# A change to a kernel

A Trainium2 kernel in Tile. Each change is traced through the code before it is run; then its result is given, and at the end why.

## The inputs

From the reference program:

~~~python
D_MODEL = 2048
BATCH = 1
SEQ = 512
DEPTH = 1
ML_HEADS = 8
ML_QK_DIM = D_MODEL // 2 // ML_HEADS
ML_V_DIM = D_MODEL // ML_HEADS
ML_QK_WIDTH = ML_HEADS * ML_QK_DIM
ML_WIDTH = ML_HEADS * ML_V_DIM
GATE_SOFTCAP = 15.0
DN_HEADS = 16
DN_HEAD_DIM = D_MODEL // DN_HEADS
DN_WIDTH = DN_HEADS * DN_HEAD_DIM
CONV_WIDTH = 4
CHUNK = 64
NORM_EPS = 1e-6
IN_SIZES = (ML_QK_WIDTH, ML_QK_WIDTH, ML_WIDTH, ML_WIDTH, ML_WIDTH, ML_HEADS, ML_HEADS,
            3 * DN_WIDTH, DN_WIDTH, DN_HEADS, DN_HEADS,
            D_MODEL, D_MODEL)
IN_DIM = sum(IN_SIZES)
OUT_DIM = ML_WIDTH + DN_WIDTH
kernel_name = "hybrid_mlstm_gdn_gated_merge"
_drawn_inputs = setup_inputs
def setup_inputs(seed: int = 0) -> dict:
    key = jax.random.key(seed)
    ks = jax.random.split(key, 13)
    x = jax.random.normal(ks[0], (BATCH, SEQ, D_MODEL), jnp.float32)
    norm_w = 1.0 + 0.05 * jax.random.normal(ks[1], (DEPTH, D_MODEL), jnp.float32)
    w_in = jax.random.normal(ks[2], (DEPTH, D_MODEL, IN_DIM), jnp.float32) * D_MODEL ** -0.5
    ml_i_bias = 0.1 * jax.random.normal(ks[3], (DEPTH, ML_HEADS), jnp.float32)
    ml_f_bias = 3.0 + 0.5 * jax.random.normal(ks[4], (DEPTH, ML_HEADS), jnp.float32)
    ml_norm_w = 1.0 + 0.05 * jax.random.normal(ks[5], (DEPTH, ML_WIDTH), jnp.float32)
    dn_conv_w = jax.random.normal(ks[6], (DEPTH, CONV_WIDTH, 3 * DN_WIDTH), jnp.float32) * CONV_WIDTH ** -0.5
    dn_a_log = jnp.log(jax.random.uniform(ks[7], (DEPTH, DN_HEADS), jnp.float32, 1.0, 16.0))
    dt = jnp.exp(jax.random.uniform(ks[8], (DEPTH, DN_HEADS), jnp.float32,
                                    math.log(1e-3), math.log(1e-1)))
    dn_dt_bias = dt + jnp.log(-jnp.expm1(-dt))
    dn_norm_w = 1.0 + 0.05 * jax.random.normal(ks[9], (DEPTH, DN_HEAD_DIM), jnp.float32)
    w_out = jax.random.normal(ks[10], (DEPTH, OUT_DIM, D_MODEL), jnp.float32) * OUT_DIM ** -0.5
    final_norm_w = 1.0 + 0.05 * jax.random.normal(ks[11], (D_MODEL,), jnp.float32)
    return {"x": x, "norm_w": norm_w, "w_in": w_in, "ml_i_bias": ml_i_bias,
            "ml_f_bias": ml_f_bias, "ml_norm_w": ml_norm_w, "dn_conv_w": dn_conv_w,
            "dn_a_log": dn_a_log, "dn_dt_bias": dn_dt_bias, "dn_norm_w": dn_norm_w,
            "w_out": w_out, "final_norm_w": final_norm_w}
def setup_inputs(seed=0):
    import zlib
    import numpy as np
    out = dict(_drawn_inputs(seed))
    spreads = {}
    factors = {'ml_i_bias': 64.0, 'ml_norm_w': 8.0, 'dn_norm_w': 4.613}
    for name, (base, spread) in spreads.items():
        noise = np.random.default_rng([zlib.crc32(name.encode()), seed]).standard_normal(out[name].shape)
        drawn = base * np.exp(spread * noise) if base else spread * noise
        out[name] = __import__('jax').numpy.asarray(drawn.astype(out[name].dtype))
    for name, factor in factors.items():
        out[name] = (out[name] * factor).astype(out[name].dtype)
    return out
~~~

## The kernel

This version passes the check below. Parts that the changes do not touch are left out, as marked.

~~~python
from contextlib import ExitStack
import concourse.bass as bass
import concourse.tile as tile
from concourse import mybir
from concourse.masks import make_identity
from concourse._compat import with_exitstack
F32 = mybir.dt.float32
F32R = mybir.dt.float32r
AF = mybir.ActivationFunctionType
ALU = mybir.AluOpType
PSUM = bass.MemoryType.PSUM
DRAM = bass.MemoryType.DRAM
P = 128
S = 512
NC = S // P
D = 2048
KT = D // P
NB = 256
KP = 2
NO = 512
NRAW, NSPL = 4, 4
RAHEAD, SAHEAD = 4, 3
PRIO = 1500
# ... lines 24 to 30 stand in the diff
ML_Q, ML_K, ML_V, ML_O, ML_Z = 0, 1024, 2048, 4096, 6144
ML_I = 8192
DN_Q, DN_K, DN_V, DN_Z = 8208, 10256, 12304, 14352
DN_B = 16400
# ... lines 35 to 40 stand in the diff
def hybrid_block(
    ctx: ExitStack,
    tc: tile.TileContext,
    x: bass.AP,
    norm_w: bass.AP,
    w_in: bass.AP,
    ml_i_bias: bass.AP,
    ml_f_bias: bass.AP,
    ml_norm_w: bass.AP,
    dn_conv_w: bass.AP,
    dn_a_log: bass.AP,
    dn_dt_bias: bass.AP,
    dn_norm_w: bass.AP,
    w_out: bass.AP,
    final_norm_w: bass.AP,
    out: bass.AP,
):
    nc = tc.nc
# ... lines 59 to 69 stand in the diff
    G.memset(ones2, 1.0)
    convc = cp.tile([P, 192], F32, tag="convc", name="convc")
    normc = cp.tile([P, 33], F32, tag="normc", name="normc")
    bia = cp.tile([P, 96], F32, tag="bia", name="bia")
    def load_params(tp, psp):
        nr = tp.tile([33, P], F32, tag="prow", name="nrow")
        nc.sync.dma_start(nr[0:16, :], norm_w.rearrange("(a p) -> a p", p=P))
        nc.sync.dma_start(nr[16:32, :], ml_norm_w.rearrange("(a p) -> a p", p=P))
# ... lines 78 to 80 left out
        for i in range(2):
            cr = tp.tile([96, P], F32, tag="crow", name=f"crow{i}", bufs=2)
            nc.sync.dma_start(cr, cv[i * 96:(i + 1) * 96, :])
            crs.append(cr)
        o = 0
        for ap, n in ((ml_i_bias, MLH), (ml_f_bias, MLH), (dn_a_log, DNH), (dn_dt_bias, DNH)):
            nc.sync.dma_start(bia[:, o:o + n], ap.partition_broadcast(P))
            o += n
        pt = psp.tile([P, 512], F32, tag="wk", name="pprm")
        T.transpose(pt[:, 0:33], nr, ident[0:33, 0:33])
        for i in range(2):
            T.transpose(pt[:, 64 + 96 * i:160 + 96 * i], crs[i], ident[0:96, 0:96])
        V.tensor_copy(normc[:, 0:16], pt[:, 0:16])
        V.tensor_scalar(out=normc[:, 16:32], in0=pt[:, 16:32], scalar1=0.25, scalar2=None, op0=ALU.mult)
        V.tensor_scalar(out=normc[:, 32:33], in0=pt[:, 32:33], scalar1=0.5, scalar2=None, op0=ALU.mult)
        V.tensor_scalar(out=convc, in0=pt[:, 64:256], scalar1=0.5, scalar2=None, op0=ALU.mult)
    def split_hi(hi, src):
# ... lines 98 to 136 stand in the diff
    def next_w(kind, c, k):
# ... lines 138 to 146 stand in the diff
        return tc.high_priority(offset=level * PRIO)
    clock = {"t": 0}
    active = []
    def start(gen, wait=0):
        active.append([gen, clock["t"] + wait])
    def tick():
        clock["t"] += 1
        for r in list(active):
            if r[1] <= clock["t"]:
                try:
                    r[1] = clock["t"] + (next(r[0]) or 2)
                except StopIteration:
# ... lines 159 to 201 stand in the diff
        return ps
    def proj_wide(col0, ps):
# ... lines 204 to 215 stand in the diff
    xts = []
    for c in range(NC):
        xt = p0.tile([P, D], F32, tag=f"x{c}", name=f"xt{c}")
        for i in range(2):
            nc.sync.dma_start(xt[:, i * HD:(i + 1) * HD], x[c * P:(c + 1) * P, i * HD:(i + 1) * HD])
        xts.append(xt)
    load_params(p0, psw)
    for _ in range(2):
        load_raw()
    wg = p0.tile([P, KT, 48], F32, tag="wg", name="wg")
    wgp = p0.tile([P, KT, 112], F32R, tag="wgp", name="wgp")
    wgh, wgl = wgp[:, :, 0:48], wgp[:, :, 64:112]
    G.memset(wgp[:, :, 48:64].bitcast(F32), 0.0)
    nc.sync.dma_start(wg[:, :, 0:16], w_in[:, ML_I:ML_I + 16].rearrange("(k p) n -> p k n", p=P))
    nc.sync.dma_start(wg[:, :, 16:48], w_in[:, DN_B:DN_B + 32].rearrange("(k p) n -> p k n", p=P))
    ss = p0.tile([P, NC, 2], F32, tag="ss", name="ss")
    rs = p0.tile([P, NC], F32, tag="rs", name="rs")
    mhalf = cp.tile([P, NC], F32, tag="mhalf", name="mhalf")
    G.memset(mhalf, -0.5)
    half = cp.tile([P, 2, NC], F32, tag="half", name="half")
    G.memset(half, 0.5)
    for c in range(NC):
        xt = xts[c]
        jk = p0.tile([P, HD], F32, tag="jk", name="jk", bufs=2)
        A.activation(jk, xt[:, 0:HD], AF.Square, accum_out=ss[:, c, 0:1])
        jv = p0.tile([P, HD], F32, tag="jv", name="jv", bufs=2)
        V.scalar_tensor_tensor(out=jv, in0=xt[:, HD:D], scalar=1.0, in1=xt[:, HD:D], op0=ALU.mult, op1=ALU.mult,
                               accum_out=ss[:, c, 1:2])
        V.tensor_tensor(out=rs[:, c:c + 1], in0=ss[:, c, 0:1], in1=ss[:, c, 1:2], op=ALU.add)
        V.tensor_scalar(out=rs[:, c:c + 1], in0=rs[:, c:c + 1], scalar1=1.0 / D, scalar2=EPS,
                        op0=ALU.mult, op1=ALU.add)
        G.tensor_tensor(out=rs[:, c:c + 1], in0=rs[:, c:c + 1], in1=mhalf[:, c:c + 1], op=ALU.pow)
# ... lines 248 to 281 stand in the diff
    emcol = cp.tile([P, NC, MLH], F32, tag="emcol", name="emcol")
    ngam = cp.tile([P, NC, DNH], F32, tag="ngam", name="ngam")
# ... lines 284 to 289 stand in the diff
        sml = wk.tile([P, 10, NC, 24], F32, tag="big", name="sml", bufs=2)
        gt = wk.tile([P, NC, 48], F32, tag="big", name="gt", bufs=2)
        V.tensor_copy(gt, pgt[:, :, 0:48])
        V.tensor_tensor(out=gt, in0=gt, in1=pgt[:, :, 64:112], op=ALU.add)
        tb = sml[:, 0, :, 0:16]
        A.activation(tb, gt[:, :, 16:32], AF.Tanh, scale=0.5)
        V.tensor_scalar(out=beta, in0=tb, scalar1=0.5, scalar2=0.5, op0=ALU.mult, op1=ALU.add)
        cf = sml[:, 1, :, 0:16]
        V.tensor_tensor(out=cf, in0=gt[:, :, 0:16], in1=bia[:, 0:16].unsqueeze(1).to_broadcast([P, NC, 16]), op=ALU.add)
        A.activation(cf, cf, AF.Tanh, scale=1.0 / CAP)
        y, e, z, z2, sr, sp = (sml[:, i] for i in range(2, 8))
        V.tensor_scalar(out=y[:, :, 0:8], in0=cf[:, :, 8:16], scalar1=-CAP, scalar2=None, op0=ALU.mult)
        V.tensor_tensor(out=y[:, :, 8:24], in0=gt[:, :, 32:48], in1=bia[:, 32:48].unsqueeze(1).to_broadcast([P, NC, 16]), op=ALU.add)
        V.tensor_scalar(out=cf[:, :, 0:8], in0=cf[:, :, 0:8], scalar1=CAP, scalar2=None, op0=ALU.mult)
        V.scalar_tensor_tensor(out=e, in0=y, scalar=-1.0, in1=y, op0=ALU.mult, op1=ALU.max)
        A.activation(e, e, AF.Exp, scale=-1.0)
        V.tensor_scalar(out=z, in0=e, scalar1=2.0, scalar2=None, op0=ALU.add)
        V.reciprocal(z, z)
        V.tensor_tensor(out=z, in0=z, in1=e, op=ALU.mult)
        V.tensor_tensor(out=z2, in0=z, in1=z, op=ALU.mult)
        V.tensor_scalar(out=sr, in0=z2, scalar1=2.0 / 17.0, scalar2=2.0 / 15.0, op0=ALU.mult, op1=ALU.add)
        for n in (13, 11, 9, 7, 5, 3, 1):
            V.tensor_tensor(out=sr, in0=sr, in1=z2, op=ALU.mult)
            V.tensor_scalar(out=sr, in0=sr, scalar1=2.0 / n, scalar2=None, op0=ALU.add)
        V.tensor_tensor(out=sr, in0=sr, in1=z, op=ALU.mult)
        V.scalar_tensor_tensor(out=sp, in0=y, scalar=0.0, in1=sr, op0=ALU.max, op1=ALU.add)
        V.tensor_scalar(out=sp[:, :, 0:8], in0=sp[:, :, 0:8], scalar1=-1.0, scalar2=None, op0=ALU.mult)
        ea = sml[:, 8, 0, 0:16]
        A.activation(ea, bia[:, 16:32], AF.Exp)
        V.scalar_tensor_tensor(out=sp[:, :, 8:24], in0=sp[:, :, 8:24], scalar=-1.0,
                               in1=ea.unsqueeze(1).to_broadcast([P, NC, 16]), op0=ALU.mult, op1=ALU.mult)
        yield 10
        pri = psw.tile([P, S], F32, tag="wk", name="pri")
        prf = psw.tile([P, S], F32, tag="wk", name="prf")
        prg = pso.tile([P, S], F32, tag="o", name="prg")
        for c in range(NC):
            tsl = slice(c * P, (c + 1) * P)
            T.transpose(pri[0:MLH, tsl], cf[:, c, 0:8], ident)
# ... lines 328 to 330 left out
            return wk.tile([n, S], F32, tag=tag, name=name, bufs=2 if tag == "dm" else 4)
# ... lines 332 to 339 left out
        V.tensor_tensor_scan(out=gam, data0=msk, data1=gr, initial=0.0, op0=ALU.mult, op1=ALU.add)
        nc.scalar.dma_start(rows_d[16:32, :], gam)
        V.tensor_tensor_scan(out=br, data0=msk[0:MLH, :], data1=fr, initial=0.0, op0=ALU.mult, op1=ALU.add)
        V.tensor_tensor_scan(out=mr, data0=fr, data1=ir, initial=0.0, op0=ALU.add, op1=ALU.max)
        nr, iw, ar, er = row(MLH, "nr", "ke"), row(MLH, "iw", "vn"), row(MLH, "ar", "vn"), row(MLH, "er", "vn")
        V.tensor_tensor(out=nr, in0=br, in1=mr, op=ALU.subtract)
        V.tensor_tensor(out=ar, in0=ir, in1=br, op=ALU.subtract)
        A.activation(er, mr, AF.Exp, scale=-1.0)
# ... lines 348 to 353 left out
        pc = psw.tile([P, NC, 32], F32, tag="wk", name="pc")
        for c in range(NC):
            tsl = slice(c * P, (c + 1) * P)
            T.transpose(pc[:, c, 16:32], gam[:, tsl], ident[0:DNH, 0:DNH])
            T.transpose(pc[:, c, 0:8], ar[:, tsl], ident[0:MLH, 0:MLH])
            T.transpose(pc[:, c, 8:16], er[:, tsl], ident[0:MLH, 0:MLH])
        A.activation(negeg, pc[:, :, 16:32], AF.Exp)
        V.tensor_scalar(out=ngam, in0=pc[:, :, 16:32], scalar1=-1.0, scalar2=None, op0=ALU.mult)
        V.tensor_scalar(out=negeg, in0=negeg, scalar1=-1.0, scalar2=None, op0=ALU.mult)
# ... lines 363 to 366 left out
    for i in range(NYP):
        t = wk.tile([P, S + 3], F32, tag=f"yp{i}", name=f"yp{i}", bufs=1)
        G.memset(t[:, 0:3], 0.0)
        yps.append(t)
    for i in range(NTB):
        t = wk.tile([P, NC, P], F32, tag=f"tb{i}", name=f"tb{i}", bufs=1)
        G.memset(t, 0.0)
        tbs.append(t)
        t = wk.tile([64, NC, 64], F32, tag=f"ta{i}", name=f"ta{i}", bufs=1)
        G.memset(t, 0.0)
        tas.append(t)
    cnt = {"yp": 0, "tb": 0}
    def row_bcast(r, name):
        t = wk.tile([P, NC, P], F32, tag="rb", name=name, bufs=3)
        nc.sync.dma_start(t.rearrange("p c t -> p (c t)"), rows_d[r, :].partition_broadcast(P))
        return t
    def bc(col, n):
        return col.unsqueeze(2).to_broadcast([P, NC, n])
    def conv_silu(ps, ct, dst):
        yp = yps[cnt["yp"] % NYP]
        cnt["yp"] += 1
        with urgent():
            A.copy(yp[:, 3:S + 3], ps)
        V.tensor_scalar(out=dst, in0=yp[:, 3:S + 3], scalar1=convc[:, 144 + ct:145 + ct], scalar2=None, op0=ALU.mult)
        for j in (2, 1, 0):
            V.scalar_tensor_tensor(out=dst, in0=yp[:, j:j + S], scalar=convc[:, 48 * j + ct:48 * j + ct + 1], in1=dst,
                                   op0=ALU.mult, op1=ALU.add)
# ... lines 394 to 406 stand in the diff
            with urgent():
                A.activation(jk, pk[:, c, :], AF.Square, accum_out=dst[:, c:c + 1])
    def dn_front_k(hs, kq, u):
        for j in range(2):
            h = hs[j]
            rb = row_bcast(16 + h, "gb")
            dm = wk.tile([P, NC, P], F32, tag="dm", name="dm")
            G.affine_select(out=dm, in_=rb, pattern=[[0, NC], [1, P]], channel_multiplier=-1, base=0,
                            compare_op=ALU.is_ge, fill=-1e30)
            A.activation(rb, rb, AF.Exp)
            ge = wk.tile([P, NC], F32, tag="ge", name="ge", bufs=4)
            V.tensor_copy(ge, rb[:, :, P - 1])
            for c in range(NC):
                A.activation(dm[:, c, :], dm[:, c, :], AF.Exp, bias=ngam[:, c, h:h + 1])
            u["dm"].append((dm, rb, ge))
        nk = wk.tile([P, 2, NC], F32, tag="nk", name="nk")
        cs = wk.tile([P, 2, NC], F32, tag="cs", name="cs")
        for j in range(2):
            pk = psw.tile([P, NC, P], F32, tag="wk", name="pkt")
            for c in range(NC):
                T.transpose(pk[:, c, :], kq[j][:, 0, c * P:(c + 1) * P], ident)
            token_norms(pk, nk[:, j, :])
            ke = wk.tile([P, NC, P], F32, tag="ke", name="ke", bufs=4)
            with urgent():
                A.copy(ke, pk)
            u["ke"].append(ke)
            yield 1
        V.tensor_scalar(out=nk, in0=nk, scalar1=EPS, scalar2=None, op0=ALU.add)
        V.reciprocal(cs, nk)
        for j in range(2):
            V.tensor_tensor(out=cs[:, j, :], in0=cs[:, j, :], in1=beta[:, :, hs[j]], op=ALU.mult)
        u["nk"] = nk
        for j in range(2):
            dm, eg, ge = u["dm"][j]
            G.tensor_tensor(out=dm, in0=dm, in1=bc(cs[:, j, :], P), op=ALU.mult)
            ke = u["ke"][j]
            G.tensor_tensor(out=ke, in0=ke, in1=bc(dm[:, :, P - 1], P), op=ALU.mult)
        G.tensor_tensor(out=nk, in0=nk, in1=half, op=ALU.pow)
        yield 3
        ld = dr.tile([2 * NC, 4, BS, BS], F32, tag="ld", name="ld", bufs=2)
        for j in range(2):
            aq = wk.tile([P, NC, 2, P], F32, tag="aq", name="aq", bufs=4)
            u["aq"].append(aq)
            pk = psw.tile([P, NC, P], F32, tag="wk", name="pk")
            for c in range(NC):
                tsl = slice(c * P, (c + 1) * P)
                T.matmul(pk[:, c, :], kq[j][:, 0, tsl], kq[j][:, 0, tsl], start=True, stop=True)
            with urgent():
                V.tensor_tensor(out=aq[:, :, 0, :], in0=pk, in1=u["dm"][j][0], op=ALU.mult)
# ... lines 456 to 485 left out
    def dn_front_q(hs, kq, u):
        qe = wk.tile([P, 2, NC], F32, tag="qe", name="qe")
        for j in range(2):
            pk = psw.tile([P, NC, P], F32, tag="wk", name="pqt")
# ... lines 490 to 493 left out
        V.tensor_scalar(out=qe, in0=qe, scalar1=EPS, scalar2=EPS * P, op0=ALU.add, op1=ALU.mult)
        u["qe"] = qe
        for j in range(2):
            pk = psw.tile([P, NC, P], F32, tag="wk", name="pqk")
            for c in range(NC):
                tsl = slice(c * P, (c + 1) * P)
# ... lines 500 to 507 left out
    def dn_back(j, hs, kq, u):
        h = hs[j]
        aq, qt, ke, ge = u["aq"][j], u["qt"][j], u["ke"][j], u["dm"][j][2]
        nk, qe = u["nk"], u["qe"]
        pv = psw.tile([P, NC, P], F32, tag="wk", name="pvt")
# ... lines 513 to 528 left out
        p1 = psw.tile([P, NC, BS], F32, tag="wk", name="p1")
# ... lines 530 to 539 left out
        p2 = psw.tile([P, 2, NC, BS], F32, tag="wk", name="p2")
# ... lines 541 to 552 left out
        p3 = psw.tile([P, NC, 64], F32, tag="wk", name="p3")
# ... lines 554 to 559 left out
        p4 = psw.tile([P, NC, 64], F32, tag="wk", name="p4")
# ... lines 561 to 568 left out
        for c in range(NC):
            tsl = slice(c * P, (c + 1) * P)
# ... lines 571 to 573 left out
                pr = psw.tile([P, P], F32, tag="wk", name="pr")
# ... lines 575 to 581 left out
            pw = psw.tile([P, P], F32, tag="wk", name="pw")
# ... lines 583 to 588 left out
                pst = psw.tile([P, P], F32, tag="wk", name="pst")
# ... lines 590 to 597 left out
            T.matmul(po[:, c, :], aq[:, c, 1, :], w, start=(st is None), stop=True)
            if c < NC - 1:
                st = sn
                yield 2
        jk = wk.tile([P, P], F32, tag="jk", name="jk", bufs=1)
        for c in range(NC):
            with urgent():
                A.activation(jk, po[:, c, :], AF.Square, accum_out=ssq[:, c:c + 1])
        with urgent():
            V.scalar_tensor_tensor(out=ssq, in0=ssq, scalar=1.0 / P, in1=qe[:, j, :], op0=ALU.mult, op1=ALU.add)
        rsd = wk.tile([P, NC], F32, tag="rsd", name="rsd")
        G.tensor_tensor(out=rsd, in0=ssq, in1=mhalf, op=ALU.pow)
        os_ = wk.tile([P, NC, P], F32, tag="os", name="os")
        with urgent():
            V.tensor_tensor(out=os_, in0=po, in1=bc(rsd, P), op=ALU.mult)
        yield 7
        pt = psw.tile([P, S], F32, tag="wk", name="pot")
        for c in range(NC):
            T.transpose(pt[:, c * P:(c + 1) * P], os_[:, c, :], ident)
        ht = u["g"][j]
        with urgent():
            V.scalar_tensor_tensor(out=ht, in0=pt, scalar=normc[:, 32:33], in1=ht, op0=ALU.mult, op1=ALU.mult)
        nc.sync.dma_start(h_d[KT + h], ht)
    def dn_unit(p):
        hs = (2 * p, 2 * p + 1)
        dcol = p * NB
        u = {"aq": [], "qt": [], "ke": [], "vt": [], "g": [], "dm": []}
        kq = [wk.tile([P, 2, S], F32, tag="kq", name=f"kq{h}", bufs=4) for h in hs]
        ps = proj_cm(DN_K + dcol)
        for j in range(2):
            conv_silu(ps[j], 16 + hs[j], kq[j][:, 0, :])
        start(dn_front_k(hs, kq, u), KWAIT)
        ps = proj_cm(DN_Q + dcol)
        for j in range(2):
            conv_silu(ps[j], hs[j], kq[j][:, 1, :])
        start(dn_front_q(hs, kq, u), QWAIT)
        ps = proj_cm(DN_V + dcol)
        for j in range(2):
# ... lines 636 to 648 stand in the diff
        rb = row_bcast(h, "nrb")
        iwb = row_bcast(8 + h, "iwb")
        em = wk.tile([P, NC, P], F32, tag="dm", name="em")
        G.affine_select(out=em, in_=rb, pattern=[[0, NC], [1, P]], channel_multiplier=-1, base=0,
                        compare_op=ALU.is_ge, fill=-1e30)
        for c in range(NC):
            A.activation(em[:, c, :], em[:, c, :], AF.Exp, bias=acol[:, c, h:h + 1])
        yield 4
        psc = psw.tile([P, NC, P], F32, tag="wk", name="psc")
        for c in range(NC):
            tsl = slice(c * P, (c + 1) * P)
            T.matmul(psc[:, c, :], kT[:, tsl], qT[:, tsl], start=True, stop=True)
        w = wk.tile([P, NC, P], F32, tag="vn", name="wm", bufs=4)
        with urgent():
            V.tensor_tensor(out=w, in0=psc, in1=em, op=ALU.mult)
        we = wk.tile([P, NC], F32, tag="we", name="we")
        G.tensor_copy(we, em[:, :, P - 1])
        de = wk.tile([P, NC], F32, tag="de", name="de")
        G.tensor_copy(de, iwb[:, :, P - 1])
        qi = qT.rearrange("p (c t) -> p c t", t=P)
        G.tensor_tensor(out=qi, in0=qi, in1=iwb, op=ALU.mult)
        u["em"].append((w, we, de, qi))
    def ml_rec(j, hs, kq, u):
        h = hs[j]
        v1 = u["v1"][j]
        kT = kq[j][:, 0, :]
        w, we, de, qi = u["em"][j]
        pk = psw.tile([P, NC, P], F32, tag="wk", name="mpk")
# ... lines 677 to 679 left out
        with urgent():
            V.tensor_tensor(out=kw, in0=pk, in1=bc(we, P), op=ALU.mult)
        yield 2
        hm = [wk.tile([P, NC, P], F32, tag="os", name="hm") for _ in range(2)]
        c1 = None
        for c in range(NC):
# ... lines 686 to 690 left out
            if c < NC - 1:
                pcs = psw.tile([P, NB + 1], F32, tag="wk", name="pcs")
                T.matmul(pcs, kw[:, c, :], v1[:, c, :], start=True, stop=True)
                cn = wk.tile([P, NB + 1], F32, tag="c1", name="c1")
                with urgent():
                    if c1 is None:
                        V.tensor_copy(cn, pcs)
                    else:
                        V.scalar_tensor_tensor(out=cn, in0=c1, scalar=de[:, c:c + 1], in1=pcs,
                                               op0=ALU.mult, op1=ALU.add)
                c1 = cn
            jk = wk.tile([P, NB], F32, tag="jk", name="mjk", bufs=1)
            sm = wk.tile([P, 4], F32, tag="sm", name="sm", bufs=4)
            with urgent():
                A.activation(jk, pn[:, 0:NB], AF.Square, accum_out=sm[:, 0:1])
                V.tensor_copy(sm[:, 1:2], pn[:, NB:NB + 1])
# ... lines 707 to 711 left out
                V.scalar_tensor_tensor(out=sm[:, 2:3], in0=sm[:, 0:1], scalar=1.0 / NB, in1=sm[:, 2:3],
                                       op0=ALU.mult, op1=ALU.add)
                G.tensor_tensor(out=sm[:, 3:4], in0=sm[:, 2:3], in1=mhalf[:, 0:1], op=ALU.pow)
# ... lines 715 to 717 left out
            yield 4 if c < NC - 1 else 7
        u["hm"][j] = hm
    def ml_fin(j, hs, u):
        h = hs[j]
        hm = u["hm"][j]
        for i in range(2):
            pt = psw.tile([P, S], F32, tag="wk", name="mpt")
            for c in range(NC):
                T.transpose(pt[:, c * P:(c + 1) * P], hm[i][:, c, :], ident)
            kt = 2 * h + i
            ht = u["g"][j][i]
            with urgent():
                V.scalar_tensor_tensor(out=ht, in0=pt, scalar=normc[:, 16 + kt:17 + kt], in1=ht,
                                       op0=ALU.mult, op1=ALU.mult)
            nc.sync.dma_start(h_d[kt], ht)
            yield 2
    def ml_both(hs, kq, u):
        for j in range(2):
            yield from ml_prep(j, hs, kq, u)
# ... lines 737 to 749 stand in the diff
        ps = proj_cm(ML_K + qcol)
        for j in range(2):
            with urgent():
# ... lines 753 to 767 stand in the diff
        for j in range(2):
            v1 = wk.tile([P, NC, NB + 1], F32, tag="aq", name="v1", bufs=4)
            G.memset(v1[:, :, NB:NB + 1], 1.0)
            u["v1"].append(v1)
        for c in range(NC):
            for j in range(2):
                with urgent():
                    A.copy(u["v1"][j][:, c, 0:NB], ps[c][:, j * NB:(j + 1) * NB])
        start(ml_both(hs, kq, u), 1)
    start(gates())
    for i, (kind, p) in enumerate(UNITS):
# ... lines 779 to 785 stand in the diff
        hl[base] = pool.tile([P, KT * S + (120 if base else 0)], F32R, tag="hl", name=f"hl{base}")[:, 0:KT * S].rearrange("p (k s) -> p k s", s=S)
        for k in range(KT):
            raw = wp.tile([P, S], F32, tag="wr", name="hr")
            nc.sync.dma_start(raw, h_d[base + k])
            split_hi(hh[base][:, k, :], raw)
            split_lo(hl[base][:, k, :], raw, hh[base][:, k, :])
            yield step
    def load_x(hf):
        for c in range(NC):
            for i in range(2):
                nc.sync.dma_start(hf[:, c, i * HD:(i + 1) * HD], x[c * P:(c + 1) * P, i * HD:(i + 1) * HD])
                yield 6
    h1s = ctx.enter_context(ExitStack())
    closed = False
    for b in range(GNARROW + (2 * D - GNARROW * NB) // NO):
        if b < GNARROW:
            ps = proj_tm(GATE + b * NB)
            for i in range(2):
                tg = wp.tile([P, 2, NB], F32, tag="tg", name="tgs", bufs=3)
                with urgent():
                    A.activation(tg, ps[i], AF.Tanh, scale=0.5)
                nc.sync.dma_start(tg_d[2 * i:2 * i + 2, :, b * NB:(b + 1) * NB].rearrange("c p n -> p c n"), tg)
        else:
            g0 = GNARROW * NB + (b - GNARROW) * NO
            ps = [pool.tile([P, NO], F32, tag=t, name="pg4") for pool, t in banks[(b - GNARROW + 1) % 2]]
            proj_wide(GATE + g0, ps)
            for c in range(NC):
                tg = wp.tile([P, NO], F32, tag="tg", name="tgw", bufs=3)
                with urgent():
                    A.activation(tg, ps[c], AF.Tanh, scale=0.5)
                nc.sync.dma_start(tg_d[c, :, g0:g0 + NO], tg)
        if not active and not closed:
            closed = True
            wks.close()
            h1p = h1s.enter_context(tc.tile_pool(name="h1p", bufs=1))
            start(load_h(h1p, 0, 6))
            bp = h1s.enter_context(tc.tile_pool(name="bp", bufs=1))
# ... lines 823 to 836 left out
    for nb in range(D // NO):
        nsl = slice(nb * NO, (nb + 1) * NO)
        for br in range(2):
            base = br * KT
            ps = [pool.tile([P, NO], F32, tag=t, name="py") for pool, t in banks[1 - br]]
            tgs = []
            for c in range(NC):
                pool, t = (wp, "tg") if br == 0 or c == 3 else (bp, "tgb")
                tg = pool.tile([P, NO], F32, tag=t, name="tgl", bufs=3)
                nc.sync.dma_start(tg, tg_d[c, :, br * D + nb * NO:br * D + (nb + 1) * NO])
                tgs.append(tg)
            def products(kt, c, hi, lo):
                tsl = slice(c * P, (c + 1) * P)
# ... lines 850 to 863 left out
            for c in range(NC):
                tg = tgs[c]
# ... lines 866 to 874 left out
        V.reduce_sum(out=rf[:, c:c + 1], in_=ssf[:, c, :], axis=mybir.AxisListType.X)
        V.tensor_scalar(out=rf[:, c:c + 1], in0=rf[:, c:c + 1], scalar1=1.0 / D, scalar2=EPS,
                        op0=ALU.mult, op1=ALU.add)
        G.tensor_tensor(out=rf[:, c:c + 1], in0=rf[:, c:c + 1], in1=mhalf[:, 0:1], op=ALU.pow)
        A.mul(hf[:, c, 0:HD], hf[:, c, 0:HD], rf[:, c:c + 1])
        nc.sync.dma_start(out[c * P:(c + 1) * P, 0:HD], hf[:, c, 0:HD])
        V.tensor_scalar(out=hf[:, c, HD:D - NO], in0=hf[:, c, HD:D - NO], scalar1=rf[:, c:c + 1], scalar2=None, op0=ALU.mult)
        V.scalar_tensor_tensor(out=hf[:, c, D - NO:D], in0=hf[:, c, D - NO:D], scalar=rf[:, c:c + 1], in1=fw[:, D - NO:D],
                               op0=ALU.mult, op1=ALU.mult)
# ... lines 884 to 886 left out
def kernel(**inputs):
# ... lines 888 to 892 left out
    for name in _INS:
# ... lines 894 to 897 left out
        args.append(nc.dram_tensor(f"in_{name}_dram", a.shape, mybir.dt.from_np(a.dtype), kind="ExternalInput").ap())
# ... lines 899 to 903 left out
~~~

## The check

Each version is built for the chip and then run in the instruction-level simulator with its race detector on. The run must end, and the outputs must be finite and agree with the reference within bounds. A version can fail by a data race, a semaphore race, a deadlock, NaN or inf, wrong values, a read of memory that it has not written, or a refusal by the build. The simulator fills memory that was never written with NaN and refuses most reads of bytes that still belong to an earlier tile. Tile gives a tile its slot at its first write; tiles of one tag take their slots in the order in which the code first writes them, while other ready work may be reordered; a deadlock over slots is found when the kernel is built.

## Change 1, to the kernel above

~~~diff
--- before.py
+++ after.py
@@ -24,7 +24,7 @@
 GNARROW = 4
 GLAG = 3
 KLAST = 4
-KWAIT, QWAIT = 4, 8
+KWAIT, QWAIT, BWAIT = 4, 8, 20
 EPS = 1e-6
 CAP = 15.0
 MLH, DNH = 8, 16
@@ -35,6 +35,12 @@
 GATE = 16432
 BS = 32
 NSYS = 32
+KP8 = KT // 2
+ZBLOCKS = [("z", DN_Z + p * NB, KT + 2 * p) for p in range(DNH // 2)]
+for _h in range(MLH):
+    ZBLOCKS += [("mz", ML_Z + _h * NB, 2 * _h), ("mo", ML_O + _h * NB, 2 * _h)]
+NPLAIN = 2
+NRAW8, NSPL8 = 3, 4
 UNITS = [("m", 0), ("d", 0), ("d", 1), ("m", 1), ("d", 2), ("d", 3),
          ("m", 2), ("d", 4), ("d", 5), ("m", 3), ("d", 6), ("d", 7)]
 @with_exitstack
@@ -59,11 +65,11 @@
     ctx.enter_context(tc.manual_schedule(engines={mybir.EngineType.PE}))
     V, A, G, T = nc.vector, nc.scalar, nc.gpsimd, nc.tensor
     cp = ctx.enter_context(tc.tile_pool(name="cp", bufs=1))
-    wp = ctx.enter_context(tc.tile_pool(name="wp", bufs=4))
     dr = ctx.enter_context(tc.tile_pool(name="dr", bufs=1, space=DRAM))
     rows_d = dr.tile([32, S], F32, tag="rows", name="rows_d")
     h_d = dr.tile([2 * KT, P, S], F32, tag="hd", name="h_d")
     tg_d = dr.tile([NC, P, 2 * D], F32, tag="tgd", name="tg_d")
+    g_d = dr.tile([2 * KT, P, S], F32, tag="gd", name="g_d")
     ident = cp.tile([P, P], F32, tag="ident", name="ident")
     make_identity(nc, ident)
     ones2 = cp.tile([P, 2], F32, tag="ones2", name="ones2")
@@ -98,39 +104,61 @@
         A.copy(hi, src)
     def split_lo(lo, src, hi):
         V.tensor_tensor(out=lo, in0=src, in1=hi.bitcast(F32), op=ALU.subtract)
-    plan = []
+    plan = [("i" if b < NPLAIN else "s", z[1], k) for b, z in enumerate(ZBLOCKS) for k in range(KP8)]
+    nfirst = len(plan)
     for kind, p in UNITS:
         if kind == "d":
-            cols = [b + p * NB for b in (DN_K, DN_Q, DN_V, DN_Z)]
+            cols = [b + p * NB for b in (DN_K, DN_Q, DN_V)]
             wide = []
         else:
-            c0 = 2 * p * NB
-            cols = [ML_Q + p * NB, ML_K + p * NB, ML_Z + c0, ML_O + c0, ML_Z + c0 + NB, ML_O + c0 + NB]
-            wide = [ML_V + c0]
-        plan += [("i", c, k) for c in cols for k in range(0, KT, KP)]
+            cols = [ML_Q + p * NB, ML_K + p * NB]
+            wide = [ML_V + 2 * p * NB]
+        plan += [("i", c, k) for c in cols for k in range(KP8)]
         plan += [("w", c, k) for c in wide for k in range(KT)]
-    plan += [("i", GATE + b * NB, k) for b in range(GNARROW) for k in range(0, KT, KP)]
+    plan += [("i", GATE + b * NB, k) for b in range(GNARROW) for k in range(KP8)]
     plan += [("w", c, k) for c in range(GATE + GNARROW * NB, GATE + 2 * D, NO) for k in range(KT)]
     plan += [("o", nb * NO, br * KT + k) for nb in range(D // NO) for br in range(2) for k in range(KT)]
     raws, parts = [], []
     used = [0]
+    pools = {}
+    limit = [nfirst]
+    w_pairs = w_in.rearrange("(h k p) n -> k p h n", h=2, p=P)
     def load_raw():
         kind, c, k = plan[len(raws)]
-        if kind == "i":
-            src, nk, n = w_in[k * P:(k + KP) * P, c:c + NB], KP, NB
+        if kind in "is":
+            src, nk, n = w_pairs[k][:, :, c:c + NB], KP, NB
         elif kind == "w":
-            src, nk, n = w_in[k * P:(k + 1) * P, c:c + NO], 1, NO
+            src, nk, n = w_in[k * P:(k + 1) * P, c:c + NO].rearrange("(k p) n -> p k n", p=P), 1, NO
         else:
-            src, nk, n = w_out[k * P:(k + 1) * P, c:c + NO], 1, NO
+            src, nk, n = w_out[k * P:(k + 1) * P, c:c + NO].rearrange("(k p) n -> p k n", p=P), 1, NO
+        wp = pools["wp"]
         with tc.high_priority(offset=2 * PRIO if len(raws) > RAHEAD else 0):
-            raw = wp.tile([P, nk, n], F32, tag="wr", name="wr", bufs=NRAW)
-            nc.sync.dma_start(raw, src.rearrange("(k p) n -> p k n", p=P))
-        raws.append((raw, nk, n))
+            if len(raws) < nfirst:
+                raw8 = wp.tile([P, 8, P], F32, tag="wr", name="wr8", bufs=NRAW8)
+                raw = raw8[:, 0:4, :].rearrange("p (k j) n -> p k (j n)", k=2)
+            else:
+                raw8 = None
+                raw = wp.tile([P, nk, n], F32, tag="wr", name="wr", bufs=NRAW)
+            nc.sync.dma_start(raw, src)
+        raws.append((raw8 if kind == "s" else raw, nk, n))
     def split_next():
         raw, nk, n = raws[len(parts)]
+        wp = pools["wp"]
         with tc.high_priority(offset=2 * PRIO if len(parts) > SAHEAD else 0):
-            hi = wp.tile([P, nk, n], F32R, tag="wh", name="wh", bufs=NSPL)
-            lo = wp.tile([P, nk, n], F32R, tag="wl", name="wl", bufs=NSPL)
+            if plan[len(parts)][0] == "s":
+                G.tensor_tensor(out=raw[:, 4:5, :], in0=raw[:, 0:1, :], in1=raw[:, 1:2, :], op=ALU.subtract)
+                G.tensor_tensor(out=raw[:, 6:7, :], in0=raw[:, 2:3, :], in1=raw[:, 0:1, :], op=ALU.subtract)
+                G.tensor_tensor(out=raw[:, 5:6, :], in0=raw[:, 2:3, :], in1=raw[:, 4:5, :], op=ALU.subtract)
+                G.tensor_tensor(out=raw[:, 7:8, :], in0=raw[:, 3:4, :], in1=raw[:, 5:6, :], op=ALU.subtract)
+                raw = raw[:, 1:8, :]
+                hl = wp.tile([P, 2, 7, P], F32R, tag="wh", name="wh7", bufs=NSPL8)
+                hi, lo = hl[:, 0], hl[:, 1]
+            elif len(parts) < nfirst:
+                hl = wp.tile([P, 2, 7 * P], F32R, tag="wh", name="wh8", bufs=NSPL8)
+                hi, lo = (hl[:, i, 0:nk * n].rearrange("p (k n) -> p k n", k=nk) for i in range(2))
+            else:
+                hi = wp.tile([P, nk, n], F32R, tag="wh", name="wh", bufs=NSPL)
+                lo = wp.tile([P, nk, n], F32R, tag="wl", name="wl", bufs=NSPL)
             split_hi(hi, raw)
             split_lo(lo, raw, hi)
         parts.append((hi, lo))
@@ -138,9 +166,9 @@
         i = used[0]
         assert plan[i] == (kind, c, k)
         used[0] += 1
-        while len(raws) < min(len(plan), i + RAHEAD + 1):
+        while len(raws) < min(limit[0], i + (NRAW8 if i < nfirst else RAHEAD) + 1):
             load_raw()
-        while len(parts) < min(len(plan), i + SAHEAD + 1):
+        while len(parts) < min(limit[0], i + SAHEAD + 1):
             split_next()
         return parts[i]
     def urgent(level=1):
@@ -159,43 +187,47 @@
                     active.remove(r)
     ups = ExitStack()
     up = ups.enter_context(tc.tile_pool(name="up", bufs=1, side="right"))
-    uh = up.tile([P, KT, S], F32R, tag="uh", name="uh")
-    ul = up.tile([P, KT * S + 120], F32R, tag="ul", name="ul")[:, 0:KT * S].rearrange("p (k s) -> p k s", s=S)
+    uu = up.tile([P, 2 * KT * S + 120], F32R, tag="uu", name="uu")[:, 0:2 * KT * S]
+    uu = uu.rearrange("p (k h r t) -> p k h r t", k=KT, h=2, r=2)
+    def u_all(r, kt):
+        return uu[:, kt, :, r, :]
+    def u_tile(r, kt, c):
+        return uu[:, kt, c // 2, r, (c % 2) * P:(c % 2 + 1) * P]
     pss = ctx.enter_context(ExitStack())
-    psj = pss.enter_context(tc.tile_pool(name="psj", bufs=3, space=PSUM))
-    psw = pss.enter_context(tc.tile_pool(name="psw", bufs=3, space=PSUM))
-    pso = pss.enter_context(tc.tile_pool(name="pso", bufs=2, space=PSUM))
-    banks = (((psj, "pj"),) * 3 + ((psw, "wk"),), ((psw, "wk"),) * 2 + ((pso, "o"),) * 2)
-    vbanks = ((psj, "pj"), (pso, "o"), (psj, "pj"), (psj, "pj"))
+    def open_banks():
+        psj = pss.enter_context(tc.tile_pool(name="psj", bufs=3, space=PSUM))
+        psw = pss.enter_context(tc.tile_pool(name="psw", bufs=3, space=PSUM))
+        pso = pss.enter_context(tc.tile_pool(name="pso", bufs=2, space=PSUM))
+        return psj, psw, pso
+    psj, psw, pso = open_banks()
     def proj_cm(col0, before=None):
         ps = [psj.tile([P, S], F32, tag="pj", name="pj") for _ in range(2)]
-        for kt0 in range(0, KT, KP):
-            hi, lo = next_w("i", col0, kt0)
+        for k0 in range(KP8):
+            hi, lo = next_w("i", col0, k0)
             if before is not None:
+                before(k0)
+            for j in range(2):
+                o = ps[j].rearrange("p (h t) -> p h t", h=2)
                 for k in range(KP):
-                    before(kt0 + k)
-            for j in range(2):
-                for k in range(KP):
-                    kt = kt0 + k
+                    kt = k0 + KP8 * k
                     wsl = slice(j * P, (j + 1) * P)
-                    T.matmul(ps[j], hi[:, k, wsl], uh[:, kt, :], start=(kt == 0), stop=False)
-                    T.matmul(ps[j], hi[:, k, wsl], ul[:, kt, :], start=False, stop=False)
-                    T.matmul(ps[j], lo[:, k, wsl], uh[:, kt, :], start=False, stop=(kt == KT - 1))
+                    T.matmul(o, hi[:, k, wsl], u_all(0, kt), start=(kt == 0), stop=False)
+                    T.matmul(o, hi[:, k, wsl], u_all(1, kt), start=False, stop=False)
+                    T.matmul(o, lo[:, k, wsl], u_all(0, kt), start=False, stop=(kt == KT - 1))
                 tick()
         return ps
     def proj_tm(col0):
         ps = [psj.tile([P, 2, NB], F32, tag="pj", name="pjt") for _ in range(2)]
-        for kt0 in range(0, KT, KP):
-            hi, lo = next_w("i", col0, kt0)
+        for k0 in range(KP8):
+            hi, lo = next_w("i", col0, k0)
             for c in range(NC):
                 for k in range(KP):
-                    kt = kt0 + k
+                    kt = k0 + KP8 * k
                     o = ps[c // 2][:, c % 2, :]
-                    tsl = slice(c * P, (c + 1) * P)
-                    T.matmul(o, uh[:, kt, tsl], hi[:, k, :], start=(kt == 0 and c % 2 == 0), stop=False,
+                    T.matmul(o, u_tile(0, kt, c), hi[:, k, :], start=(kt == 0 and c % 2 == 0), stop=False,
                              skip_group_check=True)
-                    T.matmul(o, uh[:, kt, tsl], lo[:, k, :], start=False, stop=False, skip_group_check=True)
-                    T.matmul(o, ul[:, kt, tsl], hi[:, k, :], start=False, stop=(kt == KT - 1),
+                    T.matmul(o, u_tile(0, kt, c), lo[:, k, :], start=False, stop=False, skip_group_check=True)
+                    T.matmul(o, u_tile(1, kt, c), hi[:, k, :], start=False, stop=(kt == KT - 1),
                              skip_group_check=True)
                 if c % 2:
                     tick()
@@ -204,12 +236,13 @@
         for kt in range(KT):
             hi, lo = next_w("w", col0, kt)
             for c in range(NC):
-                tsl = slice(c * P, (c + 1) * P)
-                T.matmul(ps[c], uh[:, kt, tsl], hi[:, 0, :], start=(kt == 0), stop=False)
-                T.matmul(ps[c], uh[:, kt, tsl], lo[:, 0, :], start=False, stop=False)
-                T.matmul(ps[c], ul[:, kt, tsl], hi[:, 0, :], start=False, stop=(kt == KT - 1))
+                T.matmul(ps[c], u_tile(0, kt, c), hi[:, 0, :], start=(kt == 0), stop=False)
+                T.matmul(ps[c], u_tile(0, kt, c), lo[:, 0, :], start=False, stop=False)
+                T.matmul(ps[c], u_tile(1, kt, c), hi[:, 0, :], start=False, stop=(kt == KT - 1))
                 if c % 2:
                     tick()
+    w1s = ExitStack()
+    pools["wp"] = w1s.enter_context(tc.tile_pool(name="wp1", bufs=1))
     p0s = ExitStack()
     p0 = p0s.enter_context(tc.tile_pool(name="p0", bufs=1))
     HD = D // 2
@@ -248,34 +281,131 @@
         V.tensor_scalar(out=xt[:, 0:HD], in0=xt[:, 0:HD], scalar1=rs[:, c:c + 1], scalar2=None, op0=ALU.mult)
         A.mul(xt[:, HD:D], xt[:, HD:D], rs[:, c:c + 1])
     def make_u(kt):
-        pool, tg = ((psw, "wk"), (pso, "o"))[kt % 2]
+        pool, tg = ((psw, "wk"), (pso, "o"))[kt // KP8]
         pt = pool.tile([P, S], F32, tag=tg, name="put")
         for c in range(NC):
             T.transpose(pt[:, c * P:(c + 1) * P], xts[c][:, kt * P:(kt + 1) * P], ident)
-        A.activation(uh[:, kt, :], pt, AF.Copy, scale=normc[:, kt:kt + 1])
-        V.scalar_tensor_tensor(out=ul[:, kt, :], in0=pt, scalar=normc[:, kt:kt + 1],
-                               in1=uh[:, kt, :].bitcast(F32), op0=ALU.mult, op1=ALU.subtract)
+        pt = pt.rearrange("p (h t) -> p h t", h=2)
+        A.activation(u_all(0, kt), pt, AF.Copy, scale=normc[:, kt:kt + 1])
+        V.scalar_tensor_tensor(out=u_all(1, kt), in0=pt, scalar=normc[:, kt:kt + 1],
+                               in1=u_all(0, kt).bitcast(F32), op0=ALU.mult, op1=ALU.subtract)
     UA = 2
-    for kt in range(UA):
-        make_u(kt)
+    korder = [k + KP8 * i for k in range(KP8) for i in range(2)]
+    for i in range(UA):
+        make_u(korder[i])
     pgr = psw.tile([P, S], F32, tag="wk", name="pgr")
-    def gate_products(kt):
-        T.matmul(pgr[0:112, :], wgp[:, kt, :], uh[:, kt, :], start=(kt == 0), stop=False, skip_group_check=True)
-        T.matmul(pgr[0:48, :], wgh[:, kt, :], ul[:, kt, :], start=False, stop=(kt == KT - 1), skip_group_check=True)
-    def first_block(kt):
-        if kt == 1:
-            split_hi(wgh, wg)
-            split_lo(wgl, wg, wgh)
-        if kt + UA < KT:
-            make_u(kt + UA)
-        if kt >= GLAG:
-            gate_products(kt - GLAG)
-    ps_first = proj_cm(plan[0][1], before=first_block)
-    for kt in range(KT - GLAG, KT):
-        gate_products(kt)
-    gr0 = wp.tile([112, S], F32, tag="tg", name="gr0", bufs=3)
+    pgr3 = pgr.rearrange("p (h t) -> p h t", h=2)
+    def gate_products(i):
+        kt = korder[i]
+        T.matmul(pgr3[0:112], wgp[:, kt, :], u_all(0, kt), start=(kt == 0), stop=False, skip_group_check=True)
+        T.matmul(pgr3[0:48], wgh[:, kt, :], u_all(1, kt), start=False, stop=(kt == KT - 1), skip_group_check=True)
+    def first_block(k0):
+        for i in (2 * k0, 2 * k0 + 1):
+            if i == 1:
+                split_hi(wgh, wg)
+                split_lo(wgl, wg, wgh)
+            if i + UA < KT:
+                make_u(korder[i + UA])
+            if i >= GLAG:
+                gate_products(i - GLAG)
+    gr_d = dr.tile([112, S], F32, tag="grd", name="gr_d")
+    ps = proj_cm(plan[0][1], before=first_block)
+    for i in range(KT - GLAG, KT):
+        gate_products(i)
+    gr0 = p0.tile([112, S], F32, tag="gr0", name="gr0")
     A.copy(gr0, pgr[0:112, :])
+    nc.sync.dma_start(gr_d, gr0)
     p0s.close()
+    f1s = ExitStack()
+    f1 = f1s.enter_context(tc.tile_pool(name="f1", bufs=1))
+    ss_u = f1.tile([P, KP8, 4, 2, NB], F32R, tag="su", name="su")
+    def make_sums():
+        for k in range(KP8):
+            a = f1.tile([P, 2, 2, NB], F32, tag="c", name="ua", bufs=3)
+            for i in range(2):
+                kt = k + KP8 * i
+                V.tensor_tensor(out=a[:, i], in0=u_all(0, kt).bitcast(F32), in1=u_all(1, kt).bitcast(F32), op=ALU.add)
+            b = f1.tile([P, 4, NB], F32, tag="th", name="us", bufs=2)
+            G.tensor_tensor(out=b[:, 0], in0=a[:, 0, 1], in1=a[:, 1, 1], op=ALU.add)
+            G.tensor_tensor(out=b[:, 2], in0=a[:, 0, 0], in1=a[:, 0, 1], op=ALU.subtract)
+            G.tensor_tensor(out=b[:, 1], in0=b[:, 0], in1=a[:, 0, 0], op=ALU.subtract)
+            G.tensor_tensor(out=b[:, 3], in0=a[:, 1, 0], in1=b[:, 1], op=ALU.subtract)
+            split_hi(ss_u[:, k, :, 0, :], b)
+            split_lo(ss_u[:, k, :, 1, :], b, ss_u[:, k, :, 0, :])
+            yield 2
+    PRODUCTS = (((0, 0), 0), ((0, 1), 2), (1, 4), (2, 5), ((1, 1), 6), (0, 3), (3, 1))
+    def left(what, k):
+        if isinstance(what, tuple):
+            return uu[:, k + KP8 * what[1], what[0]]
+        return ss_u[:, k, what]
+    gz = {}
+    def silu_out(kind, kt, q):
+        th = f1.tile([P, 4, NB], F32, tag="th", name="thq", bufs=2)
+        A.activation(th, q, AF.Tanh, scale=0.5)
+        if kind == "mo":
+            g = gz.pop(kt)
+            V.scalar_tensor_tensor(out=g, in0=th, scalar=1.0, in1=g, op0=ALU.add, op1=ALU.mult)
+        else:
+            g = f1.tile([P, 4, NB], F32, tag="c", name="gq", bufs=3)
+            V.scalar_tensor_tensor(out=g, in0=th, scalar=1.0, in1=q, op0=ALU.add, op1=ALU.mult)
+        if kind == "mz":
+            gz[kt] = g
+        else:
+            for j in range(2):
+                nc.sync.dma_start(g_d[kt + j].rearrange("p (h t) -> p h t", h=2), g[:, 1 - j:4:2, :])
+    def plain_block(kind, kt, ps):
+        q = f1.tile([P, 4, NB], F32, tag="e", name="qp", bufs=1)
+        for j in range(2):
+            with urgent():
+                A.copy(q[:, 1 - j:4:2, :], ps[j].rearrange("p (h t) -> p h t", h=2))
+        silu_out(kind, kt, q)
+    def fast_block(kind, col, kt, pf):
+        r = [pf.tile([P, 2, NB], F32, tag="r", name="r") for _ in range(7)]
+        for k in range(KP8):
+            hi, lo = next_w("s", col, k)
+            for i, (a, b) in enumerate(PRODUCTS):
+                x = left(a, k)
+                T.matmul(r[i], hi[:, b, :], x, start=(k == 0), stop=False, skip_group_check=True)
+                T.matmul(r[i][:, 0, :], lo[:, b, :], x[:, 0, :], start=False, stop=(k == KP8 - 1), skip_group_check=True)
+            tick()
+        e = f1.tile([P, 7, 2, NB], F32, tag="e", name="e", bufs=1)
+        for i in range(7):
+            with urgent():
+                if i % 3 == 2:
+                    V.tensor_copy(e[:, i], r[i])
+                else:
+                    A.copy(e[:, i], r[i])
+        m, f = e[:, :, 0, :], e[:, :, 1, :]
+        V.tensor_tensor(out=m, in0=m, in1=f, op=ALU.add)
+        def add(o, a, b, n=1):
+            a = a.unsqueeze(1).to_broadcast([P, n, NB])
+            V.tensor_tensor(out=f[:, o:o + n, :], in0=a, in1=m[:, b:b + n, :], op=ALU.add)
+        add(2, m[:, 0], 1, 2)
+        add(0, f[:, 3], 5)
+        add(1, f[:, 3], 3)
+        add(3, f[:, 0], 6)
+        add(4, f[:, 1], 4, 2)
+        silu_out(kind, kt, f[:, 2:6, :])
+    start(make_sums())
+    for b in range(NPLAIN):
+        kind, col, kt = ZBLOCKS[b]
+        if b:
+            ps = proj_cm(col)
+        plain_block(kind, kt, ps)
+    while active:
+        tick()
+    pss.close()
+    pf = pss.enter_context(tc.tile_pool(name="pf", bufs=8, space=PSUM))
+    for kind, col, kt in ZBLOCKS[NPLAIN:]:
+        fast_block(kind, col, kt, pf)
+    f1s.close()
+    w1s.close()
+    pss.close()
+    psj, psw, pso = open_banks()
+    banks = (((psj, "pj"),) * 3 + ((psw, "wk"),), ((psw, "wk"),) * 2 + ((pso, "o"),) * 2)
+    vbanks = ((psj, "pj"), (pso, "o"), (psj, "pj"), (psj, "pj"))
+    wp = pools["wp"] = ctx.enter_context(tc.tile_pool(name="wp", bufs=4))
+    limit[0] = len(plan)
     wks = ExitStack()
     wk = wks.enter_context(tc.tile_pool(name="wkp", bufs=2))
     acol = cp.tile([P, NC, MLH], F32, tag="acol", name="acol")
@@ -284,6 +414,9 @@
     negeg = cp.tile([P, NC, DNH], F32, tag="negeg", name="negeg")
     beta = cp.tile([P, NC, DNH], F32, tag="beta", name="beta")
     def gates():
+        gr0 = wp.tile([112, S], F32, tag="tg", name="gr0", bufs=3)
+        nc.sync.dma_start(gr0, gr_d)
+        yield 3
         pgt = psw.tile([P, NC, 112], F32, tag="wk", name="pgt")
         for c in range(NC):
             T.transpose(pgt[:, c, :], gr0[:, c * P:(c + 1) * P], ident[0:112, 0:112])
@@ -394,13 +527,6 @@
         th = wk.tile([P, S], F32, tag="th", name="th", bufs=3)
         A.activation(th, dst, AF.Tanh)
         V.scalar_tensor_tensor(out=dst, in0=th, scalar=1.0, in1=dst, op0=ALU.add, op1=ALU.mult)
-    def silu2(ps, dst):
-        th = wk.tile([P, S], F32, tag="th", name="thz", bufs=3)
-        with urgent():
-            A.copy(dst, ps)
-        with urgent():
-            A.activation(th, ps, AF.Tanh, scale=0.5)
-        V.scalar_tensor_tensor(out=dst, in0=th, scalar=1.0, in1=dst, op0=ALU.add, op1=ALU.mult)
     def token_norms(pk, dst):
         jk = wk.tile([P, P], F32, tag="jk", name="njk", bufs=1)
         for c in range(NC):
@@ -636,13 +762,12 @@
             vt = wk.tile([P, S], F32, tag="vn", name="vt", bufs=4)
             conv_silu(ps[j], 32 + hs[j], vt)
             u["vt"].append(vt)
-        ps = proj_cm(DN_Z + dcol)
         for j in range(2):
             g = wk.tile([P, S], F32, tag="g", name="gz", bufs=4)
-            silu2(ps[j], g)
+            nc.sync.dma_start(g, g_d[KT + hs[j]])
             u["g"].append(g)
-        start(dn_back(0, hs, kq, u), 4)
-        start(dn_back(1, hs, kq, u), 5)
+        start(dn_back(0, hs, kq, u), BWAIT)
+        start(dn_back(1, hs, kq, u), BWAIT + 1)
     def ml_prep(j, hs, kq, u):
         h = hs[j]
         kT, qT = kq[j][:, 0, :], kq[j][:, 1, :]
@@ -737,13 +862,12 @@
         for j in range(2):
             yield from ml_rec(j, hs, kq, u)
             yield from ml_fin(j, hs, u)
-    def ml_unit(p, ps=None):
+    def ml_unit(p):
         hs = (2 * p, 2 * p + 1)
         qcol, vcol = p * NB, 2 * p * NB
         u = {"v1": [], "em": [], "g": [], "hm": {}}
         kq = [wk.tile([P, 2, S], F32, tag="kq", name=f"mkq{h}", bufs=4) for h in hs]
-        if ps is None:
-            ps = proj_cm(ML_Q + qcol)
+        ps = proj_cm(ML_Q + qcol)
         for j in range(2):
             with urgent():
                 A.mul(kq[j][:, 1, :], ps[j], float(P) ** -0.5)
@@ -753,15 +877,8 @@
                 A.copy(kq[j][:, 0, :], ps[j])
         for j in range(2):
             g = [wk.tile([P, S], F32, tag="g", name="mg", bufs=4) for _ in range(2)]
-            ps = proj_cm(ML_Z + vcol + j * NB)
             for i in range(2):
-                silu2(ps[i], g[i])
-            ps = proj_cm(ML_O + vcol + j * NB)
-            for i in range(2):
-                th = wk.tile([P, S], F32, tag="th", name="tho", bufs=3)
-                with urgent():
-                    A.activation(th, ps[i], AF.Tanh, scale=0.5)
-                V.scalar_tensor_tensor(out=g[i], in0=th, scalar=1.0, in1=g[i], op0=ALU.add, op1=ALU.mult)
+                nc.sync.dma_start(g[i], g_d[2 * hs[j] + i])
             u["g"].append(g)
         ps = [pool.tile([P, NO], F32, tag=t, name="pv4") for pool, t in vbanks]
         proj_wide(ML_V + vcol, ps)
@@ -779,7 +896,7 @@
         if kind == "d":
             dn_unit(p)
         else:
-            ml_unit(p, ps_first if i == 0 else None)
+            ml_unit(p)
     hh, hl = {}, {}
     def load_h(pool, base, step):
         hh[base] = pool.tile([P, KT, S], F32R, tag="hh", name=f"hh{base}")
~~~

### Trace

1. The hunks in order.
   - Constants: `BWAIT` 20, `KP8` 8, 24 `ZBLOCKS`, `NPLAIN` 2, new slot counts.
   - Pool `wp` leaves the top. DRAM `g_d` is added.
   - `plan` puts the gate columns first. `load_raw` and `split_next` pick a pool by phase; `next_w` bounds its look-ahead by `limit[0]`.
   - `uh`/`ul` become `uu` (k, token half, hi/lo, t). The PSUM pools move into `open_banks`.
   - `proj_cm`, `proj_tm` and `make_u` take the k order k0, k0+8; `proj_wide` keeps its order.
   - New phase: `make_sums`, `plain_block` and `fast_block` in pools `f1`, `pf` and `wp1`. The old pools are then reopened.
   - `gates` reloads `gr_d`. `silu2` goes. `dn_unit` and `ml_unit` read `g_d` instead of projecting Z and O.

2. Do the weight pairs match the activations? `w_pairs` maps row h*1024+k*128+p to [k][p, h], so k-tile h*8+k, and `kt = k0 + KP8 * k` agrees. For k0=0 the tiles are 0 and 8, for k0=4 they are 4 and 12, for k0=7 they are 7 and 15. Thus `start=(kt == 0)` is the first matmul and `stop` is the last. In `proj_tm` only c even, kt 0 starts. The odd half of the bank then finds its bits clear and overwrites, as the Trainium skill's PSUM page describes.

3. Is the seven-product algebra right? Let w0..w3 be W(0,0), W(0,1), W(1,0), W(1,1), and a(h,t) the activations.
   - The G ops give raw4=w0-w1, raw6=w2-w0, raw5=w2-w0+w1, raw7=w3-w2+w0-w1. `raw[:, 1:8]` shifts the indices down by one.
   - The sums are b0=a01+a11, b2=a00-a01, b1=b0-a00, b3=a10-b1.
   - Products: r0=a00·w1, r1=a10·w3, r2=b1·raw5, r3=b2·raw6, r4=a11·raw7, r5=b0·raw4, r6=b3·w2.
   - r0+r1 is C(0,1). U2=r0+r2, U3=U2+r3=a01·w1+a11·raw5. U3+r4 is C(1,1), U3+r5 is C(1,0), U2+r5+r6 is C(0,0).
   - The `add` calls leave f[2:6] as C01, C00, C11, C10. `g[:, 1 - j:4:2, :]` takes entries 1,3 for j=0 and 0,2 for j=1, which are the two token halves. Values agree.

4. Does each r bank sum correctly? `x` is [hi, lo] of 256 each, so the first matmul fills 512 columns, and `lo` times hi adds into half 0. At k=0 the start comes first and the second accumulates. One group occupies each bank.

5. Are the new bytes written before use? raw8 rows 4 to 7 are written by G before the split. Plain blocks read only rows 0 to 3. `ss_u` is filled at ticks 1, 3, ..., 15 and `while active: tick()` drains the generator before any fast block. `g_d` slots KT+2p+j and 2h+j cover all 32, and the readers use `KT + hs[j]` and `2 * hs[j] + i`. `gr_d` is written before `p0s.close()` and reloaded under Tile's tracking.

6. Slots in the new phase. `pf` has eight banks and a block uses seven; the copies to `e` release them, and `e` waits only for the former block's silu. A held `gz` tile takes one of three "c" slots and its `mo` block follows directly. `limit[0]` keeps weights of later plan entries out of `wp1`. None of these waits closes a cycle.

7. Space in that phase, in bytes per partition: `uu` 66016; `wp1` 12288+28672; `f1` 65536+12288+8192+14336; total 207328. Printed `cp` tiles, padded to 32 bytes, add about 2944, giving 210272 against about 212,800. It fits by the printed tiles; hidden `cp` tiles cannot be counted.

8. Does `gates` still finish in time? It begins in the first Q projection, waits 3 then 10 ticks, and `ml_both` starts after 16+16+32 ticks. `prg` takes a `pso` slot around tick 14, well before the wide block of that unit at tick 32.

9. What does removing the projections do to tick distances? A d unit falls from 64 to 48 ticks. With T the end of the V projection, `dn_back` now starts at T+20 and T+21; formerly it was V end +16+4, so the distance to the fronts is unchanged. The distance to the following m unit is another matter. Formerly the wide block came after Q, K and four Z/O projections, 96 ticks beyond the d unit's end. Now Q takes T..T+16, K takes T+16..T+32, and `proj_wide` takes T+32..T+64.

10. Which banks does that wide block hold? `vbanks = ((psj, "pj"), (pso, "o"), (psj, "pj"), (psj, "pj"))`: one of the two "o" slots, from its first matmul at T+32 until the copy after T+64. `dn_back` accumulates `po[:, c, :]` over four chunks, and both heads run in parallel, one tick apart. The declaration of `po` lies in left-out lines; "wk" has three slots, which `pr`, `pw`, `pst` of two heads and the fronts also need, and "pj" serves projections. So `pso`, with two slots, is the probable home, one per head.

11. Walk it for unit d1 followed by m1. Head 0 starts at T+20 and passes through `p1` to `p4`, then chunks with up to three `yield 2`. Head 1 is one tick behind. Two cases arise.
    - Both `po` are first written before T+32: they fill both "o" slots. `pv4` for c=1 then waits for a release that needs the chunk-3 matmul and the `os_` multiply, whose PE instruction stands later in the PE order.
    - A `po` comes after T+32: `pv4` holds one slot, head 0 takes the other, and head 1's first `po` write waits for `pv4`, whose last matmul stands behind it.

12. Can the PE step around this? `tc.manual_schedule(engines={mybir.EngineType.PE})` keeps the PE in the order of the code, so neither side can move. Escape needs both `po` lifetimes wholly before T+32 or effectively one at a time, or starting after T+64. The former leaves about 11 ticks for four solve stages plus chunks, the latter over 40 ticks of front; left-out yields could decide, but both look unlikely.

13. Other shortened margins. `kq` of d0 must be released for m1's Q about 44 ticks after `dn_back` begins, where it was 76. The "os" tag is shared by `hm`, which begins about T+76. Both tighten the same way. The "g" DMAs wait for slots without holding the PE, since weight DMAs have their own tags.

14. Weighing: algebra, shapes, DRAM order and printed space hold. The leading fault is a slot cycle on the "o" banks between `proj_wide` of m1 and the two `dn_back` generators, found at build time. It rests on `po` being in `pso`, which is not printed. If the check passes instead, the riskiest access is the `g_d` reload, closed by the matching indices in step 5. The forecast is a deadlock.

Verdict before the run: it deadlocks (chance of passing: 36 in 100).

### Result

The version deadlocked.

~~~text
DeadlockException: Deadlock detected!
Tile gb_9168 (needed by I-9169, InstDMACopy from kernel.py::514) is waiting for a slot of tag 'rb' of pool 'wkp' (bufs=3); all of that tag's slots are held by gb_9155, iwb_8879, iwb_8939.
Tile dm_9157 (needed by I-9158, InstTensorScalarAffineSelect from kernel.py::540) is waiting for a slot of tag 'dm' (without tag= or offset=, a tile's tag is its name) of pool 'wkp' (bufs=2); all of that tag's slots are held by em_8881, em_8941.
Tile mg_8443 (needed by I-8445, InstDMACopy from kernel.py::881) is waiting for a slot of tag 'g' of pool 'wkp' (bufs=4); all of that tag's slots are held by gz_7971, gz_7973, mg_8439, mg_8440.
Tile wh_8481 (needed by I-8483, InstTensorCopy from kernel.py::104) is waiting for a slot of tag 'wh' (without tag= or offset=, a tile's tag is its name) of pool 'wp' (bufs=4); all of that tag's slots are held by wh_8351, wh_8381, wh_8411, wh_8453.
Tile pv4_8448 (needed by I-8460, InstMatmult from kernel.py::239) is waiting for a slot of tag 'o' of pool 'pso' (bufs=2); all of that tag's slots are held by po_8391, po_8403.
Tile wr_8561 (needed by I-8562, InstDMACopy from kernel.py::142) is waiting for a slot of tag 'wr' (without tag= or offset=, a tile's tag is its name) of pool 'wp' (bufs=4); all of that tag's slots are held by wr_8451, wr_8479, wr_8505, wr_8533.
If the tiles on a line above must be live at the same time, raise bufs= for their tag or give some of them another tag.
  line 1017, in kernel: with tile.TileContext(nc) as tc:
~~~

## Trying a fix

Step 11's first case: `pv4_8448` waits for an "o" slot of `pso`, whose two slots `po_8391` and `po_8403` hold; the other waits likely follow. Both generators must end before `proj_wide`. The final loop's `banks[1]` has the same shortened margin, 64 ticks after the last V projection.

~~~diff
--- before.py
+++ after.py
@@ -881,4 +881,6 @@
                 nc.sync.dma_start(g[i], g_d[2 * hs[j] + i])
             u["g"].append(g)
+        while active:
+            tick()
         ps = [pool.tile([P, NO], F32, tag=t, name="pv4") for pool, t in vbanks]
         proj_wide(ML_V + vcol, ps)
@@ -926,4 +928,6 @@
             g0 = GNARROW * NB + (b - GNARROW) * NO
             ps = [pool.tile([P, NO], F32, tag=t, name="pg4") for pool, t in banks[(b - GNARROW + 1) % 2]]
+            while active and not closed:
+                tick()
             proj_wide(GATE + g0, ps)
             for c in range(NC):
~~~

Draining `active` puts every `dn_back` matmul, and what releases `po`, ahead of the wide block in the fixed PE order. The gate projections stay removed, and no tile or byte is added. In the final loop `not closed` leaves `load_h` at its own pace. The risk is a second cycle behind the first, over "kq", "aq" or "os" where d units are 48 ticks apart, or a space total in left-out lines. Counted margins there look sufficient. Chance of passing: 76 in 100.

The patched version passed the check.

The run confirms that a drained `active` removes the cycle at build time; the patched version was not run on a chip. It cures the fault but adds more order than needed: `dn_back` no longer overlaps `proj_wide`. "Both generators must end before `proj_wide`" is too strong: one released "o" slot, or another bank for `pv4`, could serve. The final loop's hunk was not tested alone and is not proven necessary. Its margin is not the same as that of the V block: its first wide block began 60 ticks after the last `dn_back(0)` became due before the change, and begins 44 ticks after it now.

## Why change 1 failed

With PE order fixed by `manual_schedule`, when a PE write needs a slot and all are held, at least one release must not need PE work placed after that write. The rule comes from the message and the code. Before the change, four Z/O projections, 64 ticks, stood between K and V, so the wide block began 92 ticks after `dn_back(0)` became due. Now 12 ticks separate them.

On a chip. The build stops while the instructions are being ordered, so no program exists and nothing reaches a chip.

The trace in hindsight. Step 11 decided it: its first case holds.

Step 10 rested on a guess, because the declaration of `po` is left out; the message confirms `pso`. Step 12 rested on unseen yields when it called an escape unlikely; the result settles that none occurred. Naming d1 and m1 is likely, since the message gives no unit number.

Step 13 named shortened margins on `kq` and "os". The patched version keeps both tags and builds, so they close no cycle there, with the generators drained before each wide V block. Step 13's remark that the "g" DMAs do not hold the PE fits the message: `wr_8533` got its slot while `mg_8443` waited. The hidden `cp` tiles of step 7 caused no refusal in the patched version.

To carry over. When a change removes or moves PE work between a generator's start and a block that shares its PSUM tag, recount the ticks. With PE in code order, check that enough accumulators holding that tag have their last matmul before the block's first write to free the slot it needs.
